# A change to a kernel

A Trainium2 kernel in raw Bass. Each change is traced through the code before it is run; then its result is given, and at the end why.

## The inputs

From the reference program:

~~~python
D_MODEL = 1024
BATCH = 1
SEQ = 256
DEPTH = 1
CHUNK = 64
GMLP_BLOCK = 128
GMLP_GROUPS = 4
GMLP_WIDTH = D_MODEL
GMLP_GROUP_DIM = GMLP_WIDTH // GMLP_GROUPS
SB_HEADS = 16
SB_HEAD_DIM = 64
SB_WIDTH = SB_HEADS * SB_HEAD_DIM
SB_QBLOCK = 128
D_FF = 2816
N_BRANCHES = 2
D_IN = 2 * GMLP_WIDTH + 3 * SB_WIDTH + N_BRANCHES * D_MODEL
EPS = 1e-6
DEPTH_2 = 2
N_MIXERS = 4
HEAD_DIM = 128
GLA_HEADS = 4
GLA_DK = D_MODEL // 2 // GLA_HEADS
GLA_DV = D_MODEL // GLA_HEADS
GLA_GATE_RANK = 16
GLA_GATE_NORMALIZER = 16.0
GLA_COLS = (GLA_HEADS * GLA_DK, GLA_HEADS * GLA_DK, GLA_HEADS * GLA_DV, GLA_HEADS * GLA_DV, GLA_GATE_RANK)
MOBA_HEADS = D_MODEL // HEAD_DIM
MOBA_BLOCK = 256
MOBA_TOPK = 3
MOBA_QCHUNK = 16
MOBA_COLS = (D_MODEL, D_MODEL, D_MODEL)
ROPE_THETA = 500000.0
ROPE_DIM = HEAD_DIM // 4
NEG_INF = -1e30
GDN_HEADS = D_MODEL // HEAD_DIM
GDN_DK = HEAD_DIM
GDN_WIDTH = GDN_HEADS * GDN_DK
GDN_CONV = 4
HGRN_HEADS = 8
HGRN_F_DIM = 128
def setup_inputs(seed=0):
    out = dict(first_inputs(seed))
    for name, value in second_inputs(seed + 1).items():
        if name != "x":
            out[name + "_2"] = value
    return out
def setup_inputs(seed=0):
    import zlib
    import numpy as np
    out = dict(_drawn_inputs(seed))
    spreads = {}
    factors = {'b_gate': 5.086,
     'gmlp_ln_g': 4.105,
     'gmlp_ln_b': 3.698,
     'ff2_norm': 2.933,
     'gla_b_gk_2': 8.0,
     'gla_norm_g_2': 8.0}
    for name, (base, spread) in spreads.items():
        noise = np.random.default_rng([zlib.crc32(name.encode()), seed]).standard_normal(out[name].shape)
        drawn = base * np.exp(spread * noise) if base else spread * noise
        out[name] = __import__('jax').numpy.asarray(drawn.astype(out[name].dtype))
    for name, factor in factors.items():
        out[name] = (out[name] * factor).astype(out[name].dtype)
    return out
~~~

## The kernel

This version passes the check below. Parts that the changes do not touch are left out, as marked.

~~~python
from contextlib import ExitStack
import numpy as np
import concourse.bass as bass
from concourse import mybir
F32 = mybir.dt.float32
FR = mybir.dt.float32r
I32 = mybir.dt.int32
ALU = mybir.AluOpType
ACT = mybir.ActivationFunctionType
AX = mybir.AxisListType.X
P = 128
D = 1024
FF = 2816
NR = 5
NS = 6
MORE = 3
HALVES = 4
NEG = -1e30
BIG = 3.0e38
ALPHA = 4.0 ** 0.25
CONSTS = 12
FIRST_EPS = 1e-6
LN_EPS = 1e-5
# ... lines 24 to 31 stand in the diff
def turn_pieces():
    rest, parts = 0.15915494309189533577, []
    for shift in (15, 28, 41, 54):
        part = np.floor(rest * 2.0 ** shift + 0.5) / 2.0 ** shift
        parts.append(float(part))
        rest -= part
    return parts
def advance(side):
    for g in list(side):
        if next(g, "end") == "end":
            side.remove(g)
def build(nc, x, ff1_norm, ff1_w_gate, ff1_w_up, ff1_w_down, mix_norm, w_in, b_gate, gmlp_ln_g, gmlp_ln_b,
          gmlp_w_s, gmlp_b_s, w_branch_a, w_branch_b, w_out, ff2_norm, ff2_w_gate, ff2_w_up, ff2_w_down,
          final_norm, positions, gla_w_in, gla_w_gk, gla_b_gk, gla_norm_g, gla_w_out, moba_w_in, moba_w_out,
          ffn_w_gu, ffn_w_down, ln_g, ln_b, out):
    ctx = ExitStack()
    with ctx:
        sems = {}
        def S(name):
            if name not in sems:
                sems[name] = ctx.enter_context(nc.semaphore("s_" + name))
            return sems[name]
# ... lines 54 to 69 left out
        ps = ctx.enter_context(nc.psum_tensor("ps", [P, 8, 512], F32))
# ... lines 71 to 82 left out
        with ExitStack() as phase:
            wh2, wl2 = [sb(n, [P, MORE, 1024], FR, phase) for n in ("wh2", "wl2")]
            ffn_tiles["f1"] = (sb("HHf1", [P, 22, 256], FR, phase), sb("HLf1", [P, 22, 256], FR, phase),
# ... lines 86 to 88 left out
            sum_tiles["f1"] = (sb("SHf1", [P, SOON, 512], FR, phase), sb("SLf1", [P, SOON, 512], FR, phase))
            diag_tiles["f1"] = ffn_tiles["f1"][3][:, 2, 0:256].rearrange("p (t n) -> p t n", t=2)
# ... lines 91 to 102 left out
        with ExitStack() as phase:
            sb("more_f2", [P, 2 * MORE, 1024], F32, phase)
            ffn_tiles["f2"] = (sb("HHf2", [P, 22, 256], FR, phase), sb("HLf2", [P, 22, 256], FR, phase),
                               sb("SGf2", [P, 2, 512], F32, phase), sb("HBf2", [P, 4, 512], F32, phase))
            sum_tiles["f2"] = (sb("SHf2", [P, SOON, 512], FR, phase), sb("SLf2", [P, SOON, 512], FR, phase))
            diag_tiles["f2"] = ffn_tiles["f2"][3][:, 2, 0:256].rearrange("p (t n) -> p t n", t=2)
# ... lines 109 to 126 left out
        with ExitStack() as phase:
            sb("more_f3", [P, 2 * MORE, 1024], F32, phase)
            ffn_tiles["f3"] = (sb("HHf3", [P, 22, 256], FR, phase), sb("HLf3", [P, 22, 256], FR, phase),
                               sb("SGf3", [P, 2, 512], F32, phase), sb("HBf3", [P, 4, 512], F32, phase))
            sum_tiles["f3"] = (sb("SHf3", [P, SOON, 512], FR, phase), sb("SLf3", [P, SOON, 512], FR, phase))
# ... lines 132 to 140 left out
        with ExitStack() as phase:
            sb("more_f4", [P, 2 * MORE, 1024], F32, phase)
            ffn_tiles["f4"] = (sb("HHf4", [P, 22, 256], FR, phase), sb("HLf4", [P, 22, 256], FR, phase),
                               sb("SGf4", [P, 2, 512], F32, phase), sb("HBf4", [P, 4, 512], F32, phase))
            sum_tiles["f4"] = (sb("SHf4", [P, SOON, 512], FR, phase), sb("SLf4", [P, SOON, 512], FR, phase))
# ... lines 146 to 159 left out
        def plan_down(f, wd):
            eight = [p for p in range(11) if p - 2 not in SEVEN[f]]
            last = eight[-5:]
            begin, mixed[f] = len(chunks), []
            def normal(p, h):
                src = wd[2 * p * P:(2 * p + 2) * P, 512 * h:512 * h + 512].rearrange("(k p) n -> p k n", p=P)
                mixed[f].append(("eight", h, len(chunks)))
                chunks.append((src, 2, 512, 2 * p))
            def seven(s):
                k = 2 * (SEVEN[f][s] + 2)
                mixed[f].append(("seven", s, len(chunks)))
                for kt, n in ((k, 1), (k + 1, 2)):
                    chunks.append((wd[kt * P:(kt + 1) * P, :].rearrange("p (k n) -> p k n", k=2), n, 512, kt))
                for _ in range(2):
                    chunks.append((None, 2, 512, k))
            rest = [(p, 0) for p in eight[2:]]
            early = [(p, 1) for p in eight if p not in last]
            for p in eight[:2]:
# ... lines 178 to 184 stand in the diff
            for p, h in rest:
                normal(p, h)
            blocks[f"{f}d0"] = (len(blocks), begin, len(chunks), 512, 22)
            begin = len(chunks)
            for p in last:
                normal(p, 1)
                mixed[f].pop()
            blocks[f"{f}d1"] = (len(blocks), begin, len(chunks), 512, 22)
        def plan_two(tag, w, c0=0):
            for h in range(2):
                block(f"{tag}{h}", w, c0 + 512 * h, 512, 8)
        plan_ffn("f1", ff1_w_gate[0], ff1_w_up[0], ff1_w_down[0])
        plan_two("vg", w_in[0], 1024)
        plan_two("u", w_in[0], 0)
        for h in range(2):
# ... lines 200 to 206 left out
        plan_ffn("f2", ff2_w_gate[0], ff2_w_up[0], ff2_w_down[0])
# ... lines 208 to 215 left out
        plan_ffn("f3", ffn_w_gu[0, :, 0:FF], ffn_w_gu[0, :, FF:], ffn_w_down[0])
# ... lines 217 to 221 left out
        plan_ffn("f4", ffn_w_gu[1, :, 0:FF], ffn_w_gu[1, :, FF:], ffn_w_down[1])
# ... lines 223 to 225 left out
        place, freed = [], []
        last_use = [-NS - MORE + i for i in range(NS + MORE)]
        for j in range(len(chunks)):
            for begin, end in held:
                if j == begin:
                    last_use[NS:] = [end] * MORE
            i = min(range(NS + MORE), key=lambda i: (last_use[i], i))
            place.append(i)
            freed.append(last_use[i])
            last_use[i] = j
        loads = [j for j in range(len(chunks)) if chunks[j][0] is not None]
        load_of = {j: r for r, j in enumerate(loads)}
        group_of = {}
        for f in FFNS:
# ... lines 240 to 246 stand in the diff
            return SC[:, 2 * second:2 * second + 2, :].rearrange("p a n -> p (a n)")
        def source(j):
            m = chunks[j][1] * chunks[j][2]
            if j in load_of:
                return raw[:, load_of[j] % NR, 0:m]
            return sums_tile(group_of[j][1] - 2)
        def source_ready(j):
            if j in load_of:
                return S(f"raw{load_of[j] % NR}"), 16 * (load_of[j] // NR + 1)
            return S("wsum" if group_of[j][1] == 2 else "wchain"), group_of[j][0] + 1
        def wh_of(j):
            return wh[:, place[j], :] if place[j] < NS else wh2[:, place[j] - NS, :]
        def wl_of(j):
            return wl[:, place[j], :] if place[j] < NS else wl2[:, place[j] - NS, :]
# ... lines 261 to 265 left out
        closing_of = {blocks[f"{f}d0"][2] - 1: f for f in FFNS}
        stretches = [(mixed[f][0][2], last_seven(f) - 3) for f in FFNS]
# ... lines 268 to 292 left out
        def aux_use(key, split, bank=None):
            if bank is None:
                bank = 4 + aux_n["turn"] % 2
                aux_n["turn"] += 1
            aux_n["fills"] += 1
            aux_n[f"aux{bank}"] += 1
            empty = (f"aux{bank}", aux_n[f"aux{bank}"])
            aux_table[key] = (bank, aux_n["fills"], [bank_free[bank]], empty, aux_n[f"hi{bank}"] + 1)
            aux_n[f"hi{bank}"] += split
            bank_free[bank] = empty
# ... lines 303 to 308 left out
        def plan_aux_x(stage, halves):
            for t, h in halves:
                aux_use(("x", stage, t, h), True)
        def plan_aux_h(f):
            if f in SCALED_FFNS:
                aux_use(("rsb", f), False, 6)
            for t in range(2):
                aux_use(("h", f, 0, t), True)
            for i, bank in enumerate((6, 4, 5)):
                bank_free[bank] = ("gathered", 3 * FFNS.index(f) + i + 1)
        ROWS = [(0, 0), (0, 1), (1, 0), (1, 1)]
        EARLY = [(0, 0), (1, 0)]
        FIRST = {2: [(0, 1)], 3: [(0, 1)], 4: ROWS[:2], 5: ROWS[:2], 6: ROWS[:2], 7: ROWS[:2]}
        LAST = {2: [(1, 1)], 3: [(1, 1)], 4: ROWS[2:], 5: ROWS[2:], 6: ROWS[2:], 7: ROWS[2:]}
        plan_aux_x(1, ROWS)
        plan_aux_h("f1")
        plan_aux_x(2, EARLY + FIRST[2] + LAST[2])
        aux_use("ws", False)
        for half in range(2):
            for t in range(2):
# ... lines 329 to 339 stand in the diff
        plan_aux_x(3, EARLY + FIRST[3] + LAST[3])
        plan_aux_h("f2")
        plan_aux_x(4, ROWS)
        for pair in range(2):
            aux_use(("la", pair), False)
        for h in range(4):
            aux_use(("st", h), False)
        for half in range(2):
            for t in range(2):
                aux_use(("o", t, half), True)
        plan_aux_x(5, ROWS)
        plan_aux_h("f3")
        plan_aux_x(6, ROWS)
        aux_use(("mqk", 0), False)
        for i in range(9):
            if i < 8:
                aux_use(("mz", i), False, 6)
            if i > 0:
                aux_use(("mpt", i - 1), False)
            if i < 7:
                aux_use(("mqk", i + 1), False)
        plan_aux_x(7, ROWS)
        plan_aux_h("f4")
# ... lines 363 to 366 left out
        def emptied(key):
            sem, count = aux_table[key][3]
            return S(sem), count
# ... lines 370 to 384 left out
        def load_chunk(e, j):
            r, src = load_of[j], chunks[j][0]
            _, n, width = src.shape
            if r >= NR:
                e.wait_ge(S("wl"), loads[r - NR] + 1)
                if loads[r - NR] in group_of:
                    e.wait_ge(S("wchain"), group_of[loads[r - NR]][0] + 1)
            e.dma_start(raw[:, r % NR, 0:n * width].rearrange("p (k n) -> p k n", k=n), src).then_inc(
                S(f"raw{r % NR}"), 16)
        def sp_program(e):
            def load_half(j, h):
                src = chunks[j][0]
                e.dma_start(raw[:, j, cols(h)], src[:, h, :]).then_inc(S(f"raw{j}" if h else f"raw{j}first"), 16)
# ... lines 398 to 422 left out
        def pe_turn(e, key, srcs):
            pe_wait_free(e, key)
            for i, src in enumerate(srcs):
# ... lines 426 to 437 left out
        def wait_parts(key_of):
            def wait(e, part, t, kt):
                if kt % 4 == 0:
                    if part == "h":
                        e.wait_ge(*high(key_of(t, kt // 4)))
                    else:
                        e.wait_ge(*emptied(key_of(t, kt // 4)))
# ... lines 445 to 496 left out
                    for stage, r, h in between[1]:
                        pe_turn_x(e, stage, r, h)
            for c in range(n):
                kt, w = k0 + c, slice(c * width, (c + 1) * width)
                if wait:
                    wait(e, "l", t, kt)
                ins = e.matmul(o, ll[:, kt, rows(t)], high[:, w], start=False, stop=kt == kts - 1)
            if t == 1:
                ins.then_inc(S("used"), 1)
            elif j == end - 1:
                ins.then_inc(S("mm0"), 1)
        def sums_of(f, s):
            if s < SOON:
                return [tile[:, s, :] for tile in sum_tiles[f]]
# ... lines 511 to 518 stand in the diff
            lower = ps[:, bank_of(f"{f}d0", 1), :]
            p1, p6, p5, p7 = [ps[:, b, :] for b in SEVEN_BANKS]
            def of_h(kt, r):
                return HH[:, kt, r], HL[:, kt, r]
            def of_sums(i):
                return SH[:, rows(i)], SL[:, rows(i)]
            if first and f in SCALED_FFNS:
                e.wait_ge(*emptied(("rsb", f)))
                e.wait_ge(*((S("x_low"), 2) if f == "f1" else (S("yl"), 8)))
            elif first and f == "f3":
                e.wait_ge(S("og"), 8)
            elif first:
                e.wait_ge(*emptied(("mz", 7)))
                e.wait_ge(S("vl"), 4)
            e.wait_ge(S("hl"), len(NARROW) * FFNS.index(f) + SEVEN[f][s] + 1)
            products = [[(of_h(k, top), p1, first, last)],
                        [(of_h(k + 1, top), upper[0], False, False), (of_sums(3), upper[1], False, False)],
                        [(of_sums(0), p5, first, last), (of_sums(2), p7, first, last)],
                        [(of_sums(1), p6, first, last), (of_h(k + 1, bottom), lower, False, False)]]
# ... lines 538 to 544 stand in the diff
                    e.matmul(o, lh, high[:, cols(i)], start=start, stop=False)
                    if i == 0:
                        e.wait_ge(S("wl"), j + c + 1)
                    e.matmul(o, lh, low[:, cols(i)], start=False, stop=False)
                for i, ((lh, ll), o, start, stop) in enumerate(pair):
                    ins = e.matmul(o, ll, high[:, cols(i)], start=False, stop=stop)
                ins.then_inc(S("used"), 1)
        def pe_turned(e, name):
            b, at, end, width, kts = blocks[name]
            for j in range(at, end):
                _, n, _, k0 = chunks[j]
                for s in range(2):
                    yield s, j - at
                    o = ps[:, bank_of(name, s), :]
                    if k0 == 0 and ev_count[name, s] > 1:
# ... lines 560 to 600 left out
        def pe_ffn(e, f, stage, halves):
# ... lines 602 to 607 left out
            def wait_h(e, part, t, kt):
                if kt < 4:
                    whole(e, part, t, kt)
                elif kt % 2 == 0:
                    e.wait_ge(S("hh" if part == "h" else "hl"), len(NARROW) * FFNS.index(f) + kt // 2 - 1)
            pe_first(e, f"{f}g0", stage, halves)
            for now in pe_gemm(e, f"{f}u0", XTH, XTL):
                if now == (0, 3) and f in SCALED_FFNS:
# ... lines 616 to 618 left out
                    e.wait_ge(S("diag"), SCALED_FFNS.index(f) + 1)
# ... lines 620 to 632 left out
            for now in pe_last(e, f"{f}d1", HH, HL, stage + 1, None, 5):
                if now == (1, 1) and f == "f1":
                    for t, h in EARLY:
                        pe_turn_x(e, 2, t, h)
        def pe_mixer(e):
# ... lines 638 to 646 left out
            def mix(half):
                for t in range(2):
                    key = ("mix", t, half)
                    pe_wait_free(e, key)
                    e.wait_ge(*emptied("ws"))
# ... lines 652 to 657 left out
            def turn_ya(half):
                for t in range(2):
                    e.wait_ge(*emptied(("mix", t, half)))
                    pe_turn(e, ("ya", t, half), [U[:, t, half * 512 + i * P:half * 512 + (i + 1) * P]
                                                 for i in range(4)])
            run("u0")
            for half, name in ((0, "u1"), (1, "q0")):
                for now in pe_gemm(e, name, XTH, XTL):
                    if now == (0, 1):
                        mix(half)
                    elif now == (0, 3):
                        turn_ya(half)
                done.add(name)
            run("k0")
            yb = set()
            def attention():
                def turn_pair(k):
                    half, sl = k // 4, slice(k * P, k * P + P)
# ... lines 676 to 681 stand in the diff
                    if k == 0:
                        e.wait_ge(S("trr"), 2)
                    else:
# ... lines 685 to 690 stand in the diff
                    for i, part in enumerate(high_low):
                        e.matmul(first[:, :, P:256], onesr[:, :], part[:, :, 256:384], start=False, stop=i == 1)
                    for i, part in enumerate(high_low):
                        ins = e.matmul(second.rearrange("p (a n) -> p a n", a=2), trir[:, :], part[:, :, 256:384],
                                       start=i == 0, stop=i == 1)
                    ins.then_inc(S("cum"), 1)
                def scores(k):
                    key, m = ("z", k), k % 2
                    pe_wait_free(e, key)
                    e.wait_ge(*emptied(("qk", k)))
                    for keys, queries in ((slice(256, 384), slice(0, 256)), (slice(384, 512), slice(P, 256))):
                        n = queries.start
                        for i in range(2):
                            r = slice(64 * i, 64 * i + 64)
                            o = ps[:, 4 + i, 0:256] if n == 0 else ps[:, 4 + i, 256:384]
# ... lines 706 to 714 left out
                    for t in range(2):
                        for i in range(2):
                            h = 2 * k + i
                            y = ps[64 * i:64 * i + 64, 7, P * t:256]
                            z = Z[:, k % 2, 384 * i + 256 * t:384 * i + 256 + P * t]
                            ins = e.matmul(y, V[:, t, 64 * h:64 * h + 64], z, start=t == 0, stop=t == 1)
                    ins.then_inc(S("y"), 1)
                turn_pair(0)
                yield
                for k in range(8 + 1):
                    if "gb1" in done and "squash" not in done:
                        done.add("squash")
                        for _ in range(2):
                            yield
                    if k < 8:
# ... lines 730 to 743 stand in the diff
                        yb.add(7)
                    yield
            side = [attention()]
            for name in ("v0", "q1", "k1", "v1", "ga0", "ga1", "gb0", "gb1"):
                run(name, side=side)
            wait_ya = wait_parts(lambda t, half: ("ya", t, half))
            for name in ("wa0", "wa1"):
                run(name, YAH, YAL, wait_ya if name == "wa0" else None, side=side)
            def wait_yb(e, part, t, kt):
                if t == 0:
                    e.wait_ge(S("yh" if part == "h" else "yl"), kt + 1)
            def turn_m(half, both=(0, 1)):
                for t in both:
                    e.wait_ge(S("mrg"), 2 * half + t + 1)
                    pe_turn(e, ("m", t, half), [GB[:, t, half * 512 + i * P:half * 512 + (i + 1) * P]
# ... lines 759 to 777 left out
        def pe_gla(e):
# ... lines 779 to 796 left out
            def gates():
# ... lines 798 to 819 left out
                def head_out(h):
# ... lines 821 to 826 left out
                    e.wait_ge(*emptied(("st", h)))
                    first, second = ps[:, out_bank(h), 0:256], ps[:, out_bank(h), 256:512]
                    e.matmul(first, STm[:, m, 0, :], VV[:, 0, vs], start=True, stop=True)
# ... lines 830 to 862 left out
        def pe_moba(e):
            done, pt, ot = set(), set(), set()
            def heads():
                def turn_head(i):
                    sl = slice(i * P, i * P + P)
                    e.wait_ge(S("rope"), 2 * (i // 4) + 2)
                    pe_turn(e, ("mqk", i), [MQ[:, 0, sl], MQ[:, 1, sl], MK[:, 0, sl], MK[:, 1, sl]])
                turn_head(0)
                yield
                for i in range(8 + 1):
                    if i < 8:
                        m, key = i % 2, ("mz", i)
                        pe_wait_free(e, key)
                        e.wait_ge(*emptied(("mqk", i)))
# ... lines 877 to 894 left out
            def values():
                for h0 in range(0, 8, 2):
# ... lines 897 to 904 left out
                    for h in range(h0, h0 + 2):
                        e.wait_ge(*emptied(("mpt", h)))
# ... lines 907 to 937 left out
        def pe_program(e):
# ... lines 939 to 949 left out
            pe_ffn(e, "f1", 1, [(1, 1)])
            pe_mixer(e)
            pe_ffn(e, "f2", 3, LAST[3])
            pe_gla(e)
            pe_ffn(e, "f3", 5, LAST[5])
            pe_moba(e)
            pe_ffn(e, "f4", 7, LAST[7])
        def act_program(e):
# ... lines 958 to 962 left out
            def high_to(last):
                while at_chunk["next"] <= min(last, len(chunks) - 1):
# ... lines 965 to 1023 left out
                    at_chunk["squares"] = (S("sq"), at_chunk["rows"])
            def tables(name):
                e.preload_act_table_set(name)
            def first_x(stage):
                for r, h in FIRST.get(stage, ()):
                    split_x(stage, r, h)
            def ffn(f, stage, halves, rs_stage, side):
                HH, HL, SG, HB = ffn_tiles[f]
                left = list(halves)
                def split_h():
                    for t in range(2):
                        key = ("h", f, 0, t)
                        split(key, HH[:, 0:4, rows(t)], aux4(key))
                def narrow():
                    for i, (c0, n) in enumerate(NARROW):
# ... lines 1039 to 1045 stand in the diff
                                if i == 0:
                                    split_h()
                                else:
                                    high_h(i - 1)
                                    if i - 1 in SEVEN[f][:SOON]:
                                        high_sums(SEVEN[f].index(i - 1))
                            if t is None:
                                steps += 1
                                advance(side)
                        steps = 0
                        for t in block(f"{f}u{c0}"):
                            if t is not None:
                                if t == 0 and i >= 2:
                                    e.wait_ge(S("hl"), len(NARROW) * FFNS.index(f) + i - 1)
                                copy_part(f"{f}u{c0}", t, HB[:, 2 + i % 2, 256 * t:256 * t + 256])
                            if t is None and steps == 0:
                                if f in SCALED_FFNS:
                                    e.wait_ge(S("scaled"), len(NARROW) * FFNS.index(f) + i + 1)
                                for r in range(2):
                                    e.wait_ge(*ev(f"{f}g{c0}", r))
                                e.activation(SG[:, i % 2, :], SG[:, i % 2, :], ACT.Silu).then_inc(S("silu"), 1)
                            if t is None:
                                steps += 1
                                advance(side)
                def copy_part(name, t, dst):
                    e.wait_ge(*product(name, t))
                    e.activation(dst, ps[:, bank_of(name, t), 256:512], ACT.Copy).then_inc(S("part"), 1)
                def high_h(i):
                    e.wait_ge(S("hsum"), len(NARROW) * FFNS.index(f) + i + 1)
# ... lines 1075 to 1081 stand in the diff
                        advance(side)
                        continue
                    if t == 0:
                        while left:
                            split_x(stage, *left.pop(0))
                        if f == "f1":
                            e.wait_ge(S("x_low"), 2)
                            for r in range(2):
                                for h in range(2):
                                    squares(r, h, S(f"x{r}{h}"), 16)
                    e.wait_ge(*product(f"{f}g0", t))
                    if rs_stage:
                        e.wait_ge(S(f"rs{t}"), rs_stage)
                    e.activation(SG[:, t, :], ps[:, bank_of(f"{f}g0", t), :], ACT.Silu,
                                 scale=rs[:, t:t + 1] if rs_stage else 1.0).then_inc(ev(f"{f}g0", t)[0], 1)
                for t in block(f"{f}u0"):
                    if t is None:
                        advance(side)
                narrow()
                steps = 0
                for t in block(f"{f}d0", 0, MORE):
                    if t is None:
# ... lines 1104 to 1110 stand in the diff
                            e.activation(SG[:, 0, :], ps[:, SEVEN_BANKS[0], :], ACT.Copy).then_inc(S("taken"), 1)
                        steps += 1
                        advance(side)
                for t in block(f"{f}d1", 5):
                    if t == 0 and f in SCALED_FFNS:
                        e.wait_ge(S("gathered"), 3 * FFNS.index(f) + 1)
                        for r in range(2):
                            squares(r, 0, *ev(f"{f}d0", r))
                    if t == 1:
                        if f == "f1":
                            for r, h in EARLY:
                                split_x(2, r, h)
                        first_x(stage + 1)
                    if t is not None and f in SCALED_FFNS:
                        squares(t, 1, *ev(f"{f}d1", t))
# ... lines 1126 to 1135 left out
            def mixer():
# ... lines 1137 to 1166 left out
                for t in block("u0"):
                    if t is not None:
                        if t == 0:
                            e.wait_ge(*emptied("ws"))
# ... lines 1171 to 1192 left out
                def attention():
                    def copy_pair(k):
                        if k >= 2:
                            e.wait_ge(*filled(("z", k - 2)))
                        e.wait_ge(*filled(("qk", k)))
                        e.activation(QK[:, k % 2, :], ps[:, aux_bank(("qk", k)), :], ACT.Copy).then_inc(
                            emptied(("qk", k))[0], 1)
# ... lines 1200 to 1203 left out
                    copy_pair(0)
                    yield
                    for k in range(8 + 1):
# ... lines 1207 to 1211 left out
                                    for half in range(2):
                                        e.wait_ge(*ev(f"{tag}{half}", t))
                                    e.activation(dst[:, t, :], dst[:, t, :], ACT.Sigmoid).then_inc(
                                        S(f"gate_{tag}"), 1)
                            tables("natural_log_exp_and_others")
                            more()
                            for _ in range(2):
                                yield
                        if k >= 2:
                            high_y(k - 2)
                        more()
                        if k < 8:
                            if k > 0:
                                e.wait_ge(S("spl"), k)
                            e.wait_ge(*emptied(("z", k)))
# ... lines 1227 to 1232 stand in the diff
                            e.activation(SP_, SP_, ACT.Ln, bias=1.0).then_inc(S("ln"), 1)
                        if k > 0:
                            e.wait_ge(S("cumz"), k)
                            e.activation(Z[:, (k - 1) % 2, :], Z[:, (k - 1) % 2, :], ACT.Exp).then_inc(S("w"), 1)
                        more()
                        yield
                        if k < 8:
                            if k > 0:
                                e.wait_ge(S("cum"), k)
                            e.wait_ge(S("spd"), k + 1)
                            e.activation(SPH[:, :], SP_, ACT.Copy).then_inc(S("sph"), 1)
                        more()
# ... lines 1245 to 1252 stand in the diff
                    plain(name, dst, half, side)
                for name in ("ga0", "ga1", "gb0", "gb1", "wa0", "wa1"):
                    no_readout(name, 0, side)
                    done.add(name)
                def split_m(half):
                    for t in range(2):
                        key = ("m", t, half)
                        split(key, YAH[:, hsl(half), rows(t)], aux4(key))
                b, at, end, width, kts = blocks["wb0"]
                for j in range(at, end):
                    high_to(lead(j - 2))
                    at_chunk["step"] = j
                    while not {2 * (j - at), 2 * (j - at) + 1} <= yb:
                        advance(side)
# ... lines 1267 to 1285 left out
            def gla():
# ... lines 1287 to 1305 left out
                def gates():
                    for pair in range(2):
                        key = ("la", pair)
                        e.wait_ge(*emptied(key))
# ... lines 1310 to 1385 left out
            def moba():
# ... lines 1387 to 1392 left out
                def heads():
                    def copy_head(i):
# ... lines 1395 to 1397 left out
                        e.activation(QKT[:, i % 2, :], ps[:, aux_bank(("mqk", i)), :], ACT.Copy).then_inc(
                            emptied(("mqk", i))[0], 1)
                    copy_head(0)
                    yield
                    for i in range(8 + 1):
                        more()
                        if i < 8:
                            e.wait_ge(S("mx"), i + 1)
                            for t, c in enumerate(parts):
                                e.activation(PR[:, i % 2, c], PR[:, i % 2, c], ACT.Exp, bias=mx[:, i, 2 + t:3 + t],
                                             accum_out=mx[:, i, 4 + t:5 + t]).then_inc(S("ex"), 1)
                        if i > 0:
                            key = ("mpt", i - 1)
                            e.wait_ge(*filled(key))
                            e.activation(PT[:, i - 1, :], ps[:, aux_bank(key), 0:384], ACT.Copy).then_inc(
                                emptied(key)[0], 1)
# ... lines 1414 to 1472 left out
            def high_half(j, h):
                e.wait_ge(S(f"raw{j}" if h else f"raw{j}first"), 16)
# ... lines 1475 to 1491 left out
            ffn("f1", 1, [], 1, [rotary_steps()])
            mixer()
            tables("silu_and_others")
            ffn("f2", 3, LAST[3], 3, ())
            gla()
            tables("silu_and_others")
            ffn("f3", 5, LAST[5], 0, ())
            moba()
            tables("silu_and_others")
            ffn("f4", 7, LAST[7], 0, ())
        def dve_program(e):
# ... lines 1503 to 1508 left out
            def weight_sums(j):
                a, b = [raw[:, load_of[i] % NR, :] for i in (j - 1, j)]
                t13, t24 = sums_tile(0), sums_tile(1)
                g = group_of[j][0]
                if g:
                    e.wait_ge(S("wl"), max(i for i in group_of if group_of[i] == (g - 1, 3)) + 1)
# ... lines 1515 to 1526 left out
            def low_to(last):
                while at_chunk["next"] <= min(last, len(chunks) - 1):
                    j = at_chunk["next"]
                    m = chunks[j][1] * chunks[j][2]
                    if j in group_of and group_of[j][1] == 1:
# ... lines 1532 to 1538 left out
            def block(name, tail=0, further=0):
                b, at, end, width, kts = blocks[name]
                tail = min(tail, end - at)
                last = end if name == "go0" else len(chunks)
                for j in range(at, end - tail):
                    low_to(min(lead(j - 2, ahead_of(j, further)), last))
# ... lines 1545 to 1549 left out
                if tail:
                    ahead = min(reach(end - tail - 2), end + 2) if name in CLOSING else lead(end - tail - 2)
                    low_to(min(ahead, end - 1) if name in OPENING else min(ahead, last))
# ... lines 1553 to 1568 left out
            def low(key, dst, src, top):
                e.wait_ge(*high(key))
                e.tensor_tensor(dst, src, top.bitcast(F32), ALU.subtract).then_inc(emptied(key)[0], 1)
# ... lines 1572 to 1575 left out
            def low_x(stage, t, half):
                key = ("x", stage, t, half)
                if stage == 1:
# ... lines 1579 to 1581 left out
                    ins.then_inc(emptied(key)[0], 1)
# ... lines 1583 to 1629 left out
            def ffn(f, stage, halves, side):
                HH, HL, SG, HB = ffn_tiles[f]
                left = list(halves)
# ... lines 1633 to 1639 left out
                def low_narrow(i):
                    top = HH[:, 4 + 2 * i:6 + 2 * i, :].rearrange("p a n -> p (a n)")
                    e.wait_ge(S("hh"), len(NARROW) * FFNS.index(f) + i + 1)
                    e.tensor_tensor(HL[:, 4 + 2 * i:6 + 2 * i, :].rearrange("p a n -> p (a n)"), HB[:, 2 + i % 2, :],
                                    top.bitcast(F32), ALU.subtract).then_inc(S("hl"), 1)
                def row_sums(i):
# ... lines 1646 to 1652 left out
                    e.tensor_tensor(s4, a12, s2, ALU.subtract).then_inc(S("ssum"), 1)
                def gather():
# ... lines 1655 to 1658 left out
                    e.wait_ge(S("taken"), FFNS.index(f) + 1)
                    if f == "f1":
                        for t in range(2):
                            for h in range(2):
                                e.wait_ge(S(f"x{t}{h}"), 16)
                    e.tensor_tensor(u2, p6, p1, ALU.add).then_inc(S("gathered"), 1)
                    own(e.scalar_tensor_tensor(x11, x11, alpha, p1, ALU.mult, ALU.add))
                    e.wait_ge(S("gathered"), 3 * FFNS.index(f) + 1)
                    own(e.scalar_tensor_tensor(x12, x12, alpha, u2, ALU.mult, ALU.add))
                    e.tensor_tensor(u3, p7, u2, ALU.add).then_inc(S("gathered"), 1)
                    wait_own()
                    own(e.tensor_tensor(x12, p5, x12, ALU.add))
                    e.wait_ge(S("gathered"), 3 * FFNS.index(f) + 2)
                    own(e.scalar_tensor_tensor(x22, x22, alpha, u3, ALU.mult, ALU.add))
                    own(e.scalar_tensor_tensor(x21, x21, alpha, u3, ALU.mult, ALU.add))
                    wait_own()
# ... lines 1675 to 1681 stand in the diff
                    return ps[:, aux_bank(("rsb", f)), 0:256].unsqueeze(1).broadcast_to([P, 2, 256])
                def narrow():
                    for i, (c0, n) in enumerate(NARROW):
                        k = len(NARROW) * FFNS.index(f) + i
                        half = [slice(256 * t, 256 * t + 256) for t in range(2)]
                        steps = 0
                        for t in block(f"{f}g{c0}"):
                            if t is not None:
                                both_parts(f"{f}g{c0}", t, 4 * k + t + 1, SG[:, i % 2, half[t]])
                                if t == 1 and f in SCALED_FFNS:
                                    for r in range(2):
                                        e.wait_ge(*ev(f"{f}g{c0}", r))
                                    if i == 0:
                                        e.wait_ge(*filled(("rsb", f)))
                                    v = SG[:, i % 2, :].rearrange("p (a n) -> p a n", a=2)
                                    e.tensor_tensor(v, v, roots(f), ALU.mult).then_inc(S("scaled"), 1)
                            elif steps == 0:
                                if i == 0:
                                    low_h()
                                else:
                                    low_narrow(i - 1)
                                    if i - 1 in SEVEN[f][:SOON]:
                                        low_sums(SEVEN[f].index(i - 1))
# ... lines 1705 to 1707 left out
                        for t in block(f"{f}u{c0}"):
# ... lines 1709 to 1712 left out
                            if t == 1:
                                for r in range(2):
                                    e.wait_ge(*ev(f"{f}u{c0}", r))
                                if f in SCALED_FFNS:
                                    v = HB[:, 2 + i % 2, :].rearrange("p (a n) -> p a n", a=2)
                                    ins = e.scalar_tensor_tensor(v, v, 0.5, roots(f), ALU.mult, ALU.mult)
                                    if i == len(NARROW) - 1:
                                        ins.then_inc(emptied(("rsb", f))[0], 1)
                                        e.wait_ge(*emptied(("rsb", f)))
# ... lines 1722 to 1728 left out
                                if i in SEVEN[f]:
# ... lines 1730 to 1756 left out
                def down(half, t):
                    name = f"{f}d{half}"
                    wait_own()
                    if (t, half) == (1, 1):
                        e.wait_ge(S("gathered"), 3 * FFNS.index(f) + 3)
                    o = product_of(name, t)
                    e.tensor_tensor(X[:, t, cols(half)], o, X[:, t, cols(half)], ALU.add).then_inc(ev(name, t)[0], 1)
                    if f not in SCALED_FFNS:
                        layer_norm(name, t, half, 6 if f == "f3" else 8)
                    elif f == "f1":
                        rms_tail(name, t, half, 1)
                    elif half == 1:
                        full_rms(t)
                steps = 0
                for t in block(f"{f}d0", 0, MORE):
# ... lines 1772 to 1778 stand in the diff
                        steps += 1
                        advance(side)
                    else:
                        down(0, t)
                for t in block(f"{f}d1", 5):
                    if t is None:
                        continue
                    if t == 1:
                        if f == "f1":
                            for r, h in EARLY:
                                low_x(2, r, h)
                        first_x(stage + 1)
                    down(1, t)
            def rotary():
# ... lines 1793 to 1840 left out
            def mixer():
# ... lines 1842 to 1889 left out
                e.tensor_copy(WT[:, :, :], aux4("ws")).then_inc(emptied("ws")[0], 1)
                def mixed(half):
                    for t in range(2):
# ... lines 1893 to 1902 left out
                        ins.then_inc(emptied(key)[0], 1)
# ... lines 1904 to 1921 left out
                def attention():
# ... lines 1923 to 1928 left out
                    for k in range(8 + 1):
# ... lines 1930 to 1934 left out
                        if k < 8:
# ... lines 1936 to 1939 left out
                            e.scalar_tensor_tensor(Z[:, k % 2, :].rearrange("p (a n) -> p a n", a=2), ps[:, 4:6, 0:384],
                                                   0.125, neg[:, :].unsqueeze(1).broadcast_to([P, 2, 384]),
                                                   ALU.mult, ALU.add).then_inc(emptied(key)[0], 1)
# ... lines 1943 to 1946 left out
                        if k > 0:
                            z = Z[:, (k - 1) % 2, :].rearrange("p (a n) -> p a n", a=2)
                            first = ps[:, 6, :].rearrange("p (a n) -> p a n", a=2)
                            second = ps[:, 7, 256:512].rearrange("p (a n) -> p a n", a=2)
                            e.wait_ge(S("cum"), k)
                            e.tensor_tensor(z[:, :, 0:256], z[:, :, 0:256], first, ALU.subtract)
                            e.tensor_tensor(z[:, :, 256:384], z[:, :, 256:384], second, ALU.subtract).then_inc(
                                S("cumz"), 1)
# ... lines 1955 to 2041 left out
            def gla():
# ... lines 2043 to 2063 left out
                def gates():
                    e.wait_ge(S("bgk"), 16)
                    for pair in range(2):
# ... lines 2067 to 2072 left out
                        ins.then_inc(emptied(key)[0], 1)
# ... lines 2074 to 2107 left out
                    def head_scores(h):
# ... lines 2109 to 2118 left out
                        e.tensor_copy(STm[:, m, 2, :], o[:, 256:384]).then_inc(emptied(key)[0], 1)
# ... lines 2120 to 2182 left out
            def moba():
# ... lines 2184 to 2207 left out
                def heads():
                    scale = 128.0 ** -0.5
                    yield
                    for i in range(8 + 1):
                        m = i % 2
                        if i < 8:
# ... lines 2214 to 2217 left out
                            e.scalar_tensor_tensor(PR[:, m, :], ps[:, aux_bank(key), 0:384], scale, neg2[:, :],
                                                   ALU.mult, ALU.add).then_inc(emptied(key)[0], 1)
                            e.wait_ge(*emptied(key))
                            for t, c in enumerate(parts):
# ... lines 2222 to 2227 left out
                        if i < 8:
# ... lines 2229 to 2232 left out
                            for t, c in enumerate(parts):
# ... lines 2234 to 2307 left out
            low_piece(("x", 1, 0, 0), 3).then_inc(emptied(("x", 1, 0, 0))[0], 1)
# ... lines 2309 to 2315 left out
            ffn("f1", 1, [(1, 0), (1, 1)], [rotary()])
            mixer()
            ffn("f2", 3, LAST[3], ())
            gla()
            ffn("f3", 5, LAST[5], ())
            moba()
            ffn("f4", 7, LAST[7], ())
# ... lines 2323 to 2457 left out
~~~

## The check

Each version is built for the chip and then run in the instruction-level simulator with its race detector on. The run must end, and the outputs must be finite and agree with the reference within bounds. A version can fail by a data race, a semaphore race, a deadlock, NaN or inf, wrong values, a read of memory that it has not written, or a refusal by the build. The simulator fills memory that was never written with NaN and refuses most reads of bytes that still belong to an earlier tile.

## Change 1, to the kernel above

~~~diff
--- before.py
+++ after.py
@@ -24,8 +24,8 @@
 INV_FREQ = [float(v) for v in np.float32(500000.0) ** (-np.arange(0, 32, 2, dtype=np.float32) / np.float32(32))]
 FFNS = ("f1", "f2", "f3", "f4")
 SCALED_FFNS = ("f1", "f2")
-SEVEN = {"f1": (4, 5, 6, 7), "f2": (1, 2, 3, 7), "f3": (1, 2, 3, 7), "f4": (1, 2, 3, 7)}
-PAIRS = 4
+SEVEN = {"f1": (4, 5, 6, 7), "f2": (1, 2, 3, 7), "f3": (1, 2, 3), "f4": (1, 2, 3, 7)}
+FIRST_PAIR = {f: sum(len(SEVEN[g]) for g in list(SEVEN)[:i]) for i, f in enumerate(SEVEN)}
 SOON = 3
 WIDE = [(0, 512)]
 NARROW = [(c0, 256) for c0 in range(512, FF, 256)]
@@ -178,7 +178,9 @@
                 normal(p, 0)
                 if early:
                     normal(*early.pop(0))
-            for s in range(PAIRS):
+            for p, h in early:
+                normal(p, h)
+            for s in range(len(SEVEN[f])):
                 if s:
                     normal(*rest.pop(0))
                 seven(s)
@@ -240,7 +242,7 @@
             for kind, s, j in mixed[f]:
                 if kind == "seven":
                     for c in range(4):
-                        group_of[j + c] = (PAIRS * FFNS.index(f) + s, c)
+                        group_of[j + c] = (FIRST_PAIR[f] + s, c)
         def last_seven(f):
             return [j for kind, s, j in mixed[f] if kind == "seven"][-1] + 3
         def sums_tile(second):
@@ -329,11 +331,11 @@
                 aux_use(("mix", t, half), False)
             for t in range(2):
                 aux_use(("ya", t, half), True)
-        aux_use(("qk", 0), False)
+        aux_use(("qk", 0), False, 6)
         for k in range(8):
             aux_pair(("z", k))
             if k + 1 < 8:
-                aux_use(("qk", k + 1), False)
+                aux_use(("qk", k + 1), False, 6)
         for half in range(2):
             for t in range(2):
                 aux_use(("m", t, half), True)
@@ -511,8 +513,8 @@
             return [XT[:, 2 * (s - SOON) + i, :, :].rearrange("p a n -> p (a n)") for i in range(2)]
         def pe_seven(e, f, s, j):
             HH, HL, SG, HB = ffn_tiles[f]
-            F, k = FFNS.index(f), 2 * (SEVEN[f][s] + 2)
-            first, last = s == 0, s == PAIRS - 1
+            k = 2 * (SEVEN[f][s] + 2)
+            first, last = s == 0, s == len(SEVEN[f]) - 1
             SH, SL = sums_of(f, s)
             top, bottom = rows(0), rows(1)
             upper = [ps[:, bank_of(f"{f}d{h}", 0), :] for h in range(2)]
@@ -538,7 +540,7 @@
             for c, pair in enumerate(products):
                 high, low = wh_of(j + c), wl_of(j + c)
                 if c == 1:
-                    e.wait_ge(S("sl"), PAIRS * F + s + 1)
+                    e.wait_ge(S("sl"), FIRST_PAIR[f] + s + 1)
                 for i, ((lh, ll), o, start, stop) in enumerate(pair):
                     if i == 0:
                         e.wait_ge(S("wh"), j + c + 1)
@@ -676,6 +678,8 @@
                     for tag in ("q", "k"):
                         for t in range(2):
                             e.wait_ge(*ev(f"{tag}{half}", t))
+                    if k >= 3:
+                        e.wait_ge(S("cumz"), k - 2)
                     pe_turn(e, ("qk", k), [Q[:, 0, sl], Q[:, 1, sl], K[:, 0, sl], K[:, 1, sl]])
                 def sums(k):
                     first, second = ps[:, 6, :].rearrange("p (a n) -> p a n", a=2), ps[:, 7, 256:512]
@@ -685,6 +689,8 @@
                         e.wait_ge(S("cumz"), k)
                         e.wait_ge(S("yl"), k)
                     e.wait_ge(S("spl"), k + 1)
+                    if k + 2 < 8:
+                        e.wait_ge(*emptied(("qk", k + 2)))
                     high_low = [part[:, :].rearrange("p (a n) -> p a n", a=2) for part in (SPH, SPL)]
                     for i, part in enumerate(high_low):
                         e.matmul(first, trir[:, :], part[:, :, 0:256], start=i == 0, stop=False)
@@ -730,14 +736,14 @@
                         scores(k)
                     if k >= 2:
                         values(k - 2)
+                    if k + 1 < 8:
+                        turn_pair(k + 1)
                     yield
                     if k > 0:
                         sums(k - 1)
                     yield
                     if k >= 2:
                         yb.add(k - 2)
-                    if k + 1 < 8:
-                        turn_pair(k + 1)
                     yield
                     if k == 8:
                         values(7)
@@ -1039,7 +1045,7 @@
                         steps = 0
                         for t in block(f"{f}g{c0}"):
                             if t == 0 and i - 2 in SEVEN[f]:
-                                e.wait_ge(S("sl"), PAIRS * FFNS.index(f) + SEVEN[f].index(i - 2) + 1)
+                                e.wait_ge(S("sl"), FIRST_PAIR[f] + SEVEN[f].index(i - 2) + 1)
                             if t is not None:
                                 copy_part(f"{f}g{c0}", t, SG[:, i % 2, 256 * t:256 * t + 256])
                             if t is None and steps == 0:
@@ -1075,7 +1081,7 @@
                     e.activation(HH[:, 4 + 2 * i:6 + 2 * i, :].rearrange("p a n -> p (a n)"), HB[:, 2 + i % 2, :],
                                  ACT.Copy).then_inc(S("hh"), 1)
                 def high_sums(s):
-                    e.wait_ge(S("ssum"), PAIRS * FFNS.index(f) + s + 1)
+                    e.wait_ge(S("ssum"), FIRST_PAIR[f] + s + 1)
                     e.activation(sums_of(f, s)[0], SG[:, SEVEN[f][s] % 2, :], ACT.Copy).then_inc(S("sh"), 1)
                 for t in block(f"{f}g0", 4):
                     if t is None:
@@ -1104,7 +1110,7 @@
                         if steps == 0:
                             high_h(len(NARROW) - 1)
                             e.wait_ge(S("used"), blocks[f"{f}u{NARROW[-1][0]}"][2])
-                            for s in range(SOON, PAIRS):
+                            for s in range(SOON, len(SEVEN[f])):
                                 high_sums(s)
                         if at_chunk["step"] == last_seven(f):
                             e.wait_ge(S("used"), last_seven(f) + 1)
@@ -1227,6 +1233,8 @@
                             a = own(e.activation(SP_, Z[:, k % 2, :], ACT.Abs))
                             e.wait_ge(S("act"), a)
                             a = own(e.activation(SP_, SP_, ACT.Exp, scale=-1.0))
+                        if k + 1 < 8:
+                            copy_pair(k + 1)
                         yield
                         if k < 8:
                             e.wait_ge(S("act"), a)
@@ -1245,8 +1253,6 @@
                         yield
                         if k == 8:
                             high_y(7)
-                        if k + 1 < 8:
-                            copy_pair(k + 1)
                         yield
                 side = [attention()]
                 for name, dst, half in (("v0", V, 0), ("q1", Q, 1), ("k1", K, 1), ("v1", V, 1)):
@@ -1675,7 +1681,7 @@
                     e.tensor_tensor(x22, p5, x22, ALU.add).then_inc(S("gathered"), 1)
                 def low_sums(s):
                     top, low_part = sums_of(f, s)
-                    e.wait_ge(S("sh"), PAIRS * FFNS.index(f) + s + 1)
+                    e.wait_ge(S("sh"), FIRST_PAIR[f] + s + 1)
                     e.tensor_tensor(low_part, SG[:, SEVEN[f][s] % 2, :], top.bitcast(F32), ALU.subtract).then_inc(
                         S("sl"), 1)
                 def roots(f):
@@ -1772,7 +1778,7 @@
                     if t is None:
                         if steps == 0:
                             low_narrow(len(NARROW) - 1)
-                            for s in range(SOON, PAIRS):
+                            for s in range(SOON, len(SEVEN[f])):
                                 low_sums(s)
                         if at_chunk["step"] == last_seven(f):
                             gather()
~~~

### Trace

1. The diff, hunk by hunk.
- `SEVEN["f3"]` drops 7; `PAIRS` becomes the table `FIRST_PAIR`.
- `plan_down` flushes leftover `early` and loops over `len(SEVEN[f])`.
- `group_of`, and the `sl`, `ssum` and `sh` thresholds, use `FIRST_PAIR[f] + s`.
- `qk` aux fills are pinned to PSUM bank 6.
- `pe_seven`: `last` follows the group length.
- `turn_pair` waits on `cumz`; `sums` waits on `emptied(("qk", k + 2))`.
- PE `turn_pair(k + 1)` and ACT `copy_pair(k + 1)` move to the first stage of trip k.
- ACT and DVE `range(SOON, ...)` use the group length.

2. Group numbers. `FIRST_PAIR` is f1 0, f2 4, f3 8, f4 11. f3 raises `ssum`, `sh` and `sl` three times (9, 10, 11), and f4's s=0 waits for 12. `group_of[...]` gives 8, 9, 10 to f3 and 11 to f4, so `wsum` and `wchain` waits at g + 1 have no gap. With `PAIRS * index` f4 would have started at 12 after 11 increments; the table removes that.

3. `plan_down("f3")` by hand. `eight` is 0, 1, 2, 6, 7, 8, 9, 10 and `last` is 6..10. `rest` is (2,0), (6,0), (7,0), (8,0), (9,0), (10,0); `early` is (0,1), (1,1), (2,1). The first loop emits (0,0), (0,1), (1,0), (1,1), leaving (2,1), which `for p, h in early: normal(p, h)` emits. Then s0, (2,0), s1, (6,0), s2, and (7..10,0). The d0 half has rows 0, 1, 2, 6..10 plus sevens 3, 4, 5, and d1 has 0, 1, 2 plus 6..10: eleven pairs each, none missing or doubled. For the other lists `eight` has seven members, `early` two, and the new loop is empty.

4. Chunk (2,1) now comes before (2,0). Could PE read HH/HL rows 4 and 5 before they are written, if only h=0 chunks wait? The dispatching lines are left out. Even so, from the third narrow trip ACT does `e.wait_ge(S("hl"), len(NARROW) * FFNS.index(f) + i - 1)` before `copy_part`, whose bank readout must be finished before PE reuses the gate and up banks for later trips. At i=2 that is hl at least 19, so narrow trip 0 is already split. The rows are ready long before the down block.

5. The short group in `pe_seven`. For f3 s=0 has `first` and s=2 has `last`, so p1, p5, p6 and p7 start and stop once. `upper[1]`, the d1 bank, is started by (0,1), before s0. `range(SOON, 3)` is empty, so XT is not used for f3 sums; s=0..2 use the three slots of `sum_tiles`. At `last_seven(f)` ACT overwrites `SG[:, 0, :]` with bank 1. Trip 8 also uses SG slot 0, but `high_h(8)` on ACT already waited `hsum`, the product that consumes it. Nothing else in that copy depends on a fourth group.

6. Bank 6 shared by `qk` and `sums`. The full bank is `first`, and each `qk` fill is read from there by ACT. PE order:
- start: turn 0.
- k=0: scores 0, turn 1 (free when qk0 is emptied).
- k=1: scores 1, turn 2, then sums 0, which waits `emptied(("qk", 2))`.
- k=2: scores 2, values 0, turn 3 (`cumz` at least 1), sums 1 (waits qk3 emptied and `cumz` 1).
- k=6: turn 7 waits `cumz` 5, sums 5 waits qk7 emptied.
- k=7: sums 6, no later turn; k=8: sums 7.
At each turn(k+1) the last sums issued is k-2, and `cumz` k-1 marks DVE's second subtraction, which follows the read of `first` in DVE's queue. VectorE is strict FIFO, and the increment fires on completion of the second. The Trainium skill on PSUM says two engines in one bank and quadrant collide; both directions, ACT read against sums and DVE read against turn, are covered by these waits.

7. Accumulation bits. The Trainium skill's PSUM page says a first matmul clears the whole bank's bits. Do transposes disturb an open group? `sums` runs to `stop` without a turn between, and its first matmul covers both halves with `start=i == 0`. No partial sum is open in bank 6 across a turn.

8. Aux counters. Plan order is qk0, z0, qk1, z1, ...; PE order is turn 0, scores 0, turn 1, scores 1, turn 2. `filled` counts match. Removing eight alternating turns leaves parity unchanged (the body of `aux_pair` is left out). The first bank 6 user after f1 inherits `("gathered", 1)`; f2's `rsb` inherits qk7's `aux6`. DVE's read of sums 7 is earlier than `rsb`: ACT's `w` for head 7 follows `cumz` 8, and values 7 and y follow before mixing ends. `aux6` increments pass from DVE (rsb) to ACT (qk) to DVE, each gated by the previous release.

9. Can the early copy deadlock? ACT trip k: `emptied(("z", k))`, Abs, Exp, then `copy_pair(k + 1)`, needing turn k+1 and z k-1. PE reaches turn k+1 after scores k and values k-2, which need qk k emptied (ACT trip k-1) and `w` k-1 (ACT trip k-1). Its `cumz` k-1 needs sums k-2, issued in PE trip k-1, which needed qk k emptied, again ACT trip k-1. PE then runs sums k-1, which needs ACT's copy in trip k, with nothing later. No cycle for k = 0, 3 or 6.

10. The half switch: turn 4 waits `ev` of q1 and k1. If it moved before PE's own k1 matmuls, PE would hang. Apart from the one with the two `squash` yields, each attention trip has four yields on PE (after scores, after sums, after `yb`, and the last). Turn 0 is advance 1, and before the `squash` yields trip k's first stage is advance 2 + 4k, so turn 4 moves from 16 to 14. Blocks v0, q1, k1 have 4 chunks each (8 k-tiles, two per chunk), 12 in all. With one advance per chunk, 14 lies in v1. `run` is left out, but eight advances per block would have put the old 16 inside q1. ACT's trip also has four yields, so `copy_pair(4)` is its advance 14, in v1 as well, after `plain` finished k1. The margin shrinks by two but holds.

11. QK buffers. `copy_pair(k)` still waits `filled(("z", k - 2))` before reusing `QK[:, k % 2, :]`, and `scores(k)` still waits `emptied(("qk", k))`. The earlier call cannot overwrite a pair being read.

12. Weighing. No fault was followed to an end. The riskiest new access is the transpose of qk into bank 6 while DVE may still read the sums there; `e.wait_ge(S("cumz"), k - 2)` closes it, with `emptied(("qk", k + 2))` for the other side. Remaining doubt sits in the unseen helpers (`run`, `aux_pair`, `held`). The forecast is that the version passes.

Verdict before the run: it passes the check (chance of passing: 79 in 100).

### Result

The version passed the check.

## Why change 1 passed

A near version deadlocked:

~~~text
DeadlockException: Deadlock detected!
simulate(): machine quiescent with 16 timeline(s) still parked — deadlock:
  Core 0: DVE waits for PE, PE waits for DVE.
  Core 0: DVE is stuck at I-11777 (TensorTensor, kernel.py:1958): s_cum (Sem151) is 0 and m
~~~

From that version to this one:

~~~diff
--- before.py
+++ after.py
@@ -679,6 +679,6 @@
                         for t in range(2):
                             e.wait_ge(*ev(f"{tag}{half}", t))
-                    if k >= 2:
-                        e.wait_ge(S("cumz"), k - 1)
+                    if k >= 3:
+                        e.wait_ge(S("cumz"), k - 2)
                     pe_turn(e, ("qk", k), [Q[:, 0, sl], Q[:, 1, sl], K[:, 0, sl], K[:, 1, sl]])
                 def sums(k):
~~~

The delicate place is bank 6, which now holds both the `qk` transposes and the `first` half of `sums`. PE issues turn 2 in trip 1 before sums 0, turn 3 in trip 2 before sums 1, and so on: when `turn_pair(k)` runs, the newest sums issued is k - 3. Its products are read once `cumz` reaches k - 2, so `if k >= 3:` with `e.wait_ge(S("cumz"), k - 2)` asks for exactly the last reader and nothing later. In the other direction `e.wait_ge(*emptied(("qk", k + 2)))` holds sums k until ACT has copied the transpose that it will overwrite. That copy is reached because `copy_pair(k + 1)` moved earlier as well.

The near version asked `turn_pair(2)` for `cumz` 1. That increment follows DVE's subtractions, which wait for `cum` 1, which only sums 0 raises, and sums 0 stands behind turn 2 on the same queue. The message fits: DVE is parked on a TensorTensor with `s_cum` at 0, and PE and DVE wait on each other. PE's instruction is not printed; likely it is turn 2. The rule comes from the code: a wait may not need an increment that its own queue issues later.

On a chip. No chip run of this version is shown, and a pass in the simulator leaves that open.

The trace in hindsight. The `bank 1` of step 5 is unsupported: ACT copies `SEVEN_BANKS[0]`, the bank the code calls p1, and its number is not printed. Steps 6 and 9 decided it. Step 6 lists turn 2 before sums 0 and turn 3 waiting for `cumz` 1; recounted, turn(k+1) needs `cumz` k - 1, and the last sums issued is k - 2, as written. Step 9 finds no cycle, which the run confirms; the near version shows that one count more closes the cycle. Step 12 names the same wait as what closes the riskiest access, so for the bank conflict rather than for the deadlock.

Step 10 rests on a guessed one advance per chunk, and steps 4 and 8 lean on left-out lines; the pass settles in the simulator that turn 4 does not hang and that the aux counts agree.

To carry over. When a PSUM bank becomes shared and a producer moves earlier in its queue, list that queue's issue order and check that each new wait counts only increments whose cause is already issued, yet still covers the last reader of the bank.
